# A change to a kernel

A Trainium2 kernel in Tile for eight cores. Each change is traced through the code before it is run; then its result is given, and at the end why.

## The inputs

From the reference program:

~~~python
D_MODEL = 1024
BATCH = 1
SEQ = 1024
DEPTH = 1
HEAD_DIM = 64
ATT_HEADS = 8
ATT_WIDTH = ATT_HEADS * HEAD_DIM
RWKV_HEADS = 8
RWKV_WIDTH = RWKV_HEADS * HEAD_DIM
MIX_WIDTH = ATT_WIDTH + RWKV_WIDTH
D_FF = 2816
N_DIRS = 2
DECAY_LORA = 64
ICLR_LORA = 64
GATE_LORA = 128
DILATED_PATTERNS = ((128, 1), (512, 4), (2048, 16))
ROPE_THETA = 10000.0
NORM_EPS = 1e-6
GN_EPS = 64e-5
ATT_IN = 3 * ATT_WIDTH
RWKV_IN = 3 * RWKV_WIDTH + N_DIRS * DECAY_LORA + N_DIRS * ICLR_LORA + GATE_LORA
IN_WIDTH = ATT_IN + RWKV_IN
kernel_name = "hymba_rwkv7_dilated_macaron_block"
_drawn_inputs = setup_float32
def setup_float32(seed: int = 0) -> dict:
    key = jax.random.key(0)
    keys = iter(jax.random.split(key, 40))
    def rnd(shape, scale):
        return scale * jax.random.normal(next(keys), (DEPTH,) + shape, jnp.float32)
    def gain(shape):
        return 1.0 + rnd(shape, 0.05)
    def unif(shape, lo, hi):
        return jax.random.uniform(next(keys), (DEPTH,) + shape, jnp.float32, lo, hi)
    x = jax.random.normal(next(keys), (BATCH, SEQ, D_MODEL), jnp.float32)
    return {
        "x": x,
        "ffn1_pre_g": gain((D_MODEL,)),
        "ffn1_w_gate": rnd((D_MODEL, D_FF), D_MODEL ** -0.5),
        "ffn1_w_up": rnd((D_MODEL, D_FF), D_MODEL ** -0.5),
        "ffn1_w_down": rnd((D_FF, D_MODEL), D_FF ** -0.5),
        "ffn1_post_g": gain((D_MODEL,)),
        "mix_pre_g": gain((D_MODEL,)),
        "w_in": rnd((D_MODEL, IN_WIDTH), D_MODEL ** -0.5),
        "rwkv_mu_prev": unif((RWKV_IN,), 0.0, 0.5),
        "rwkv_mu_next": unif((RWKV_IN,), 0.0, 0.5),
        "rwkv_w0": unif((N_DIRS, RWKV_WIDTH), -4.0, 1.0),
        "rwkv_w2": rnd((N_DIRS, DECAY_LORA, RWKV_WIDTH), 0.5 * DECAY_LORA ** -0.5),
        "rwkv_a0": rnd((N_DIRS, RWKV_WIDTH), 0.3),
        "rwkv_a2": rnd((N_DIRS, ICLR_LORA, RWKV_WIDTH), 0.5 * ICLR_LORA ** -0.5),
        "rwkv_g2": rnd((GATE_LORA, RWKV_WIDTH), GATE_LORA ** -0.5),
        "rwkv_k_k": 0.85 + rnd((RWKV_WIDTH,), 0.05),
        "rwkv_k_a": gain((RWKV_WIDTH,)),
        "rwkv_r_k": rnd((RWKV_HEADS, HEAD_DIM), 0.1),
        "rwkv_lnx_w": gain((RWKV_WIDTH,)),
        "rwkv_lnx_b": rnd((RWKV_WIDTH,), 0.02),
        "attn_out_g": gain((ATT_WIDTH,)),
        "w_out": rnd((MIX_WIDTH, D_MODEL), MIX_WIDTH ** -0.5),
        "mix_post_g": gain((D_MODEL,)),
        "ffn2_pre_g": gain((D_MODEL,)),
        "ffn2_w_gate": rnd((D_MODEL, D_FF), D_MODEL ** -0.5),
        "ffn2_w_up": rnd((D_MODEL, D_FF), D_MODEL ** -0.5),
        "ffn2_w_down": rnd((D_FF, D_MODEL), D_FF ** -0.5),
        "ffn2_post_g": gain((D_MODEL,)),
    }
def setup_float32(seed=0):
    import zlib
    import numpy as np
    out = dict(_drawn_inputs(seed))
    spreads = {}
    factors = {'rwkv_w2': 4.219,
     'rwkv_k_k': 123.809,
     'rwkv_k_a': 2.857,
     'rwkv_lnx_w': 3.8,
     'rwkv_lnx_b': 23.374,
     'ffn2_post_g': 3.939,
     'attn_out_g': 3.042,
     'rwkv_r_k': 4.221}
    for name, (base, spread) in spreads.items():
        noise = np.random.default_rng([zlib.crc32(name.encode()), seed]).standard_normal(out[name].shape)
        drawn = base * np.exp(spread * noise) if base else spread * noise
        out[name] = __import__('jax').numpy.asarray(drawn.astype(out[name].dtype))
    for name, factor in factors.items():
        out[name] = (out[name] * factor).astype(out[name].dtype)
    return out
def setup_inputs():
    return {k: jnp.asarray(v).astype(jnp.bfloat16) for k, v in setup_float32(0).items()}
~~~

## The kernel

This version passes the check below. Parts that the changes do not touch are left out, as marked.

~~~python
import math
import ml_dtypes
import numpy as np
import concourse.bass as bass
from concourse import mybir
from concourse.libnrt import PhysicalAddress, logical_to_physical_core_id
from concourse.replica_groups import get_dma_mask_from_physical
A = mybir.AluOpType
F = mybir.ActivationFunctionType
X = mybir.AxisListType.X
BF = mybir.dt.bfloat16
F32 = mybir.dt.float32
GRP = [list(range(8))]
D, FF, H, HD, S = 1024, 2816, 8, 64, 1024
ALL = ("core_a", "core_b", "hbm")
CW = math.exp(-0.5)
KAPPA = 1.194731830736173
def _route(arm, src, dst):
    base = arm.logical - arm.logical % 8
    ps, pd = (logical_to_physical_core_id(base + r) for r in (src, dst))
    pa = PhysicalAddress.from_phys(pd)
    return dict(pid=pa.pnc, routing_id=pa.rid, dma_engine_mask=get_dma_mask_from_physical(ps, pd))
def _engines(arm, src, dst):
    return _route(arm, src, dst)["dma_engine_mask"].bit_count()
# ... lines 25 to 78 left out
def kernel(tc, ins, outs):
    nc = tc.nc
    PE, V, ACT, G, SP = nc.tensor, nc.vector, nc.scalar, nc.gpsimd, nc.sync
# ... lines 82 to 86 left out
    EARLY = off['cos'][0]
    from contextlib import ExitStack
    with ExitStack() as top:
# ... lines 90 to 95 left out
        xs2 = wp1.tile([128, 2, D], BF, name="xs2")
# ... lines 97 to 102 left out
        con = cp.tile([128, EARLY], BF, name="con")
        ACT.dma_start(out=con[:, 0:128], in_=cdram[:, 0:128])
        def C(k):
            a, b = off[k]
            return con[:, a:b] if b <= EARLY else con2[:, a - EARLY:b - EARLY]
        mhalf = cp.tile([128, 8], F32, name="mhalf")
        G.memset(mhalf[:], -0.5)
        def gcol(name, eng=SP):
            b = cp.tile([128, 8], BF, name=name + "_gb")
            eng.dma_start(out=b[:], in_=ins[name][0].rearrange("(k p) -> p k", p=128))
            return b
        def grow(name, n=D, pool=cp):
            t = pool.tile([128, n], BF, name=name + "_gr")
            SP.dma_start(out=t[:], in_=ins[name][0:1, :].broadcast_to([128, n]))
            return t
        gp1 = gcol("ffn1_pre_g", ACT)
        gp1f = cp.tile([128, 8], F32, name="gp1f")
        G.tensor_copy(gp1f[:], gp1[:])
        yall = cp.tile([128, 8, 128], BF, name="yall")
        class Ordered:
            def __init__(self, eng):
                self.eng, self.last = eng, None
            def __getattr__(self, name):
                fn = getattr(self.eng, name)
                def call(*a, **k):
                    d_ = fn(*a, **k)
                    if self.last is not None:
                        tc.add_manual_dep(d_.ins, self.last.ins.name, NOSYNC, reason="in order")
                    self.last = d_
                    return d_
                return call
        SYNC = mybir.DependencyInfo(mybir.DependencyClass.Sync, mybir.DependencyReason.DATA)
        NOSYNC = mybir.DependencyInfo(mybir.DependencyClass.NoSync, mybir.DependencyReason.DATA)
        def after(d_, trig):
            tc.add_manual_dep(d_.ins, trig.ins.name, SYNC, reason="collective first")
        def gate(trig):
            g = sp.tile([1, 1], F32, name="gate_t", bufs=4)
            m = G.memset(g[:], 0.0)
            tc.add_manual_dep(m.ins, trig.ins.name, NOSYNC, reason="behind the send")
            return m
        def rstd_of(ss):
            v = sp.tile([128, 1], F32, name="rs_v", bufs=2)
            V.scalar_tensor_tensor(v[:], ss[:, 0:1], 1e-6, ss[:, 1:2], A.add, A.add)
            r = sp.tile([128, 1], F32, name="rs_r", bufs=2)
            G.tensor_tensor(r[:], v[:], mhalf[:, 0:1], A.pow)
            return r
        def warm(alloc, rhs, n):
            t = alloc()
            for _ in range(n):
                PE.matmul(t[:], C("ident"), rhs, start=True, stop=True)
        HH = [slice(0, 512), slice(512, 1024)]
        def sumsq(srcs):
            ss = sp.tile([128, 2], F32, name="ss", bufs=2)
            for i in range(2):
                junk = sp.tile([128, 512], BF, name="junk", bufs=2)
                ACT.activation(junk[:], srcs[i], F.Square, scale=1.0 / 32, accum_out=ss[:, i:i + 1])
            return ss
        def transpose_in(xn, gb, psum, tag):
            hT = []
            for i in range(2):
                pt = psum.tile([128, 4, 128], BF, name="ptr", tag=tag)
                for k in range(4):
                    PE.transpose(pt[:, k, :], xn[i][:, k * 128:(k + 1) * 128], C("ident"))
                t = sp.tile([128, 4, 128], BF, name=f"hT{i}")
                d_ = V.tensor_tensor(t[:], pt[:], gb[:, 4 * i:4 * i + 4].unsqueeze(2).broadcast_to([128, 4, 128]), A.mult)
                hT.append(t)
                evac = d_
            return (lambda k: hT[k // 4][:, k % 4, :]), evac
        def postnorm(pf, gq, src, scale, dst):
            pg, ss = [], sumsq([p[:] for p in pf])
            for i in range(2):
                t = sp.tile([128, 512], F32, name="pn_t", bufs=2)
# ... lines 175 to 179 left out
            def fin(keep, then):
                for i in range(2):
                    d_ = V.scalar_tensor_tensor(keep[:, HH[i]], pg[i][:], r[:], src[:, HH[i]], A.mult, A.add)
                    tc.add_manual_dep(d_.ins, then.ins.name, NOSYNC, reason="the projection first")
            return fin
        wi = wip.tile([128, 8, 3456], BF, name="wi")
# ... lines 186 to 190 left out
        for i, (f0, nf) in enumerate(F1):
            t = wp1.tile([128, 2, 8, nf * 128], BF, name=f"wgu{i}")
            wgu.append(t)
        wd1 = wp1.tile([128, 11, D], BF, name="wd1")
        win = ins["w_in"][0].rearrange("(k p) n -> p k n", p=128)
        prow = cp.tile([16, 128], BF, name="prow")
        G.memset(prow[:], 0.0)
        wbd = cp.tile([128, 2, 128], BF, name="wbd")
        G.memset(wbd[:], 0.0)
        w0r = cp.tile([1, 128], BF, name="w0r")
        g2s = cp.tile([128, 64], BF, name="g2s")
        lnw, lnb, ago = (cp.tile([128, 64], BF, name=n_) for n_ in ("lnw", "lnb", "ago"))
        gpm, gp2 = cp.tile([128, 8], BF, name="gpm"), cp.tile([128, 8], BF, name="gp2")
        gq1 = wp1.tile([128, D], BF, name="gq1")
        on128, on64 = cp.tile([128, 128], BF, name="on128"), cp.tile([64, 1], BF, name="on64")
        on1, onf = cp.tile([1, 128], BF, name="on1"), cp.tile([128, 128], F32, name="onf")
# ... lines 207 to 230 left out
        def load(o_, i_, n=2):
            d_ = SP.dma_start(out=o_, in_=i_)
            for _ in range(min(n, len(small))):
                a_, b_ = small.pop(0)
                SP.dma_start(out=a_, in_=b_)
            return d_
        def load_wi(a_, b_, g=None):
            d_ = load(wi[:, :, a_:b_], win[:, :, a_:b_], 3)
            if g is not None:
                after(d_, g)
# ... lines 241 to 251 left out
        fall = [wp1.tile([128, 512], BF, name=f"fall{i}") for i in range(2)]
        fmine = [wp1.tile([128, 512], BF, name=f"fmine{i}") for i in range(2)]
        h1 = sp.tile([128, D], F32, name="h1")
        with tc.psum_pool(name="f1a", bufs=1) as pfp, tc.psum_pool(name="f1b", bufs=3) as ps:
            hT2 = wp1.tile([128, 8, 2, 128], BF, name="hT2")
            for j in range(2):
                pt = ps.tile([128, 8, 128], BF, name="ptr", tag="gu")
# ... lines 259 to 267 left out
            rdf, rbc = wp1.tile([128, 2, 128], F32, name="rdf"), wp1.tile([128, 2, 128], F32, name="rbc")
            for j in range(2):
                ss = sp.tile([128, 1], F32, name="ss1", bufs=2)
                junk = wp1.tile([128, D], BF, name="junk1", bufs=2)
                ACT.activation(junk[:], xs2[:, j, :], F.Square, scale=1.0 / 32, accum_out=ss[:])
                V.tensor_scalar(ss[:], ss[:], 1e-6, None, A.add)
                r = sp.tile([128, 1], F32, name="rs_r", bufs=2)
                G.tensor_tensor(r[:], ss[:], mhalf[:, 0:1], A.pow)
                V.tensor_scalar(rdf[:, j], C("ident"), r[:], None, A.mult)
            aT = wp1.tile([128, 11, 256], BF, name="aT1")
            gus = []
            for i, (f0, nf) in enumerate(F1):
                for j in range(nf):
                    gu = ps.tile([128, 2, 256], F32, name="gu")
# ... lines 282 to 286 left out
                    if f0 + j == 1:
                        pr = pfp.tile([128, 256], F32, name="pr")
# ... lines 289 to 292 left out
                    for c, gu in gus:
                        gn = wp1.tile([128, 2, 256], F32, name="gn", bufs=2)
                        V.tensor_tensor(gn[:], gu[:], rbc[:].rearrange("p a b -> p (a b)").unsqueeze(1).broadcast_to([128, 2, 256]), A.mult)
                        sl = wp1.tile([128, 256], BF, name="sl", bufs=2)
# ... lines 297 to 299 left out
            pf2 = [[pfp.tile([128, 512], F32, name=f"pf{j}{i}") for i in range(2)] for j in range(2)]
            def down(j, hh, last=True):
                for c in range(11):
                    PE.matmul(pf2[j][hh][:], aT[:, c, 128 * j:128 * j + 128],
                              wd1[:, c, hh * 512:(hh + 1) * 512], start=(c == 0), stop=(c == 10 and last))
            with tc.collective(replica_groups=GRP, shared_outs=[f_[:] for f_ in fall], sems=2, stream="pair") as cc:
# ... lines 306 to 317 left out
                g1 = G.tensor_copy(sp.tile([1, 1], BF, name="gate_b")[:], fmine[1][0:1, 0:1])
# ... lines 319 to 324 left out
            warm(lambda: ps.tile([128, 512], F32, name="wu", tag="gu"), fall[1][:], 15)
            pcp = ps.tile([128, 16], BF, name="pcp", tag="gu")
            PE.transpose(pcp[:], prow[:], con[0:16, 0:16])
            pcol, pcb, cen = cp.tile([128, 16], F32, name="pcol"), cp.tile([128, 16], BF, name="pcb"), cp.tile([128, 5], F32, name="cen")
# ... lines 329 to 334 left out
            omka = cp.tile([128, 1], F32, name="omka")
            G.tensor_scalar(omka[:], kac, -1.0, 1.0, A.mult, A.add)
            dum = sp.tile([1, 1], F32, name="dum")
            hb = [sp.tile([128, 512], BF, name=f"hb{i}") for i in range(2)]
# ... lines 339 to 344 left out
        con2 = ex.tile([128, ncon - EARLY], BF, name="con2")
        mdt = ex.tile([8, 1024], BF, name="mdt")
        everyR = ex2.tile([128, 8, 192], BF, name="everyR")
        everyA = ex.tile([128, 8, 196], BF, name="everyA")
        lall = ex2.tile([128, 8, 3, 130], BF, name="lall")
        mineR = wip.tile([128, 8, 192], BF, name="mineR")
        mineA = wip.tile([128, 8, 196], BF, name="mineA")
        lm = wip.tile([128, 3, 130], BF, name="lm")
        lt_ = wip.tile([128, 384], BF, name="lt_")
        G.memset(lm[:], 0.0)
        qT, kT = ex.tile([128, 1024], BF, name="qT"), ex.tile([128, 1024], BF, name="kT")
        G.memset(mineA[:, :, 192:196], 1.0)
        HF = [slice(0, 64), slice(64, 128)]
# ... lines 358 to 362 left out
        def E(name, shape=(128, 1024), dt=BF):
            pool = ex if name in ("dv", "zv", "sgd", "prod", "AR", "be", "ka", "DC") else ex2
            return pool.tile(list(shape), dt, name=name, tag=dict(tmp="th").get(name, name))
        oPE, oV, oACT, oG = (Ordered(e_) for e_ in (nc.tensor, nc.vector, nc.scalar, nc.gpsimd))
        with tc.psum_pool(name="zps", bufs=7) as zp, tc.psum_pool(name="zpt", bufs=1) as zpt:
            hT, evac = transpose_in(hb, gpm, zp, "zt")
# ... lines 369 to 371 left out
            def zcols(o, n, behind=None):
                zt = zp.tile([128, 512], F32, name="zt")
                for k in range(8):
                    d_ = PE.matmul(zt[:, 0:n], hT(k), wi[:, k, o:o + n], start=(k == 0), stop=(k == 7))
                    if behind is not None and k == 0:
                        tc.add_manual_dep(d_.ins, behind.ins.name, NOSYNC, reason="lora first")
                return zt
            zt = zcols(3072, 384)
            ACT.activation(lt_[:], zt[:, 0:384], F.Copy, scale=rz[:])
            def zpart(zt, o, ks):
                for k in ks:
                    PE.matmul(zt[:], hT(k), wi[:, k, o:o + 512], start=(k == 0), stop=(k == 7))
            def zout(o, dst, on_act, behind=None, zt=None):
                zt = zcols(o, 512, behind) if zt is None else zt
                z3 = zt[:].rearrange("p (c d) -> p c d", d=64)
                if on_act:
                    ACT.activation(dst, z3, F.Copy, scale=rz[:])
                else:
                    V.tensor_scalar(dst, z3, rz[:], None, A.mult)
            zout(1536, mineR[:, :, 0:64], False)
            zl = zpt.tile([128, 3, 128], BF, name="zl")
# ... lines 393 to 399 left out
            with tc.collective(replica_groups=GRP, shared_outs=[everyR[:], lall[:], everyA[:]], sems=3) as cc:
# ... lines 401 to 417 left out
                ZU = lambda shape=(128, 512), dt=F32: zp.tile(list(shape), dt, name="zt")
                tc.no_sync_barrier()
                PE, V, ACT, G = oPE, oV, oACT, oG
                V.tensor_tensor(lall[:, 1:8, :, 1], lall[:, 1:8, :, 1], lall[:, 0:7, :, 129], A.add)
                V.tensor_tensor(lall[:, 0:7, :, 128], lall[:, 0:7, :, 128], lall[:, 1:8, :, 0], A.add)
                th, sgd, sgw, aa = E("th"), E("sgd"), E("sgw", (128, 8, 128)), E("aa")
                zrk, zv = E("zrk", (128, 1026)), E("zv", (64, 1026))
                for t in (zrk, zv):
# ... lines 426 to 428 left out
                ACT.activation(v3(th[:]), lall[:, :, 0, 1:129], F.Tanh)
                for hh in range(2):
                    pl = ZU()
                    PE.matmul(pl[:], wbd[:, 1, :], lall[:, 4 * hh:4 * hh + 4, 1, 1:129], start=True, stop=True)
                    pls.append(pl)
                ACT.activation(aa[:, hs(0)], pls[0][:], F.Sigmoid, bias=a0c)
                for hh in range(2):
                    pl = ZU((128, 4, 128))
                    PE.matmul(pl[:], on1[:], w0r[:].unsqueeze(1).broadcast_to([1, 4, 128]), start=True, stop=False)
                    for i in range(4):
                        PE.matmul(pl[:, i, :], th[:, 512 * hh + 128 * i:512 * hh + 128 * i + 128], wbd[:, 0, :], start=False, stop=(i == 3))
                    ACT.activation(sgw[:, 4 * hh:4 * hh + 4, :], pl[:], F.Sigmoid)
                    if hh == 0:
                        pt = ZU((128, 1024), BF)
                        for i in range(8):
                            PE.transpose(pt[:, 128 * i:128 * i + 128], everyR[:, i, 0:128], C("ident"))
                        V.tensor_copy(zrk[:, 1:1025], pt[:])
                ACT.activation(aa[:, hs(1)], pls[1][:], F.Sigmoid, bias=a0c)
                ACT.activation(v3(sgd[:]), lall[:, :, 2, 1:129], F.Sigmoid)
                pv = zpt.tile([64, 1024], BF, name="zl")
                for i in range(8):
                    PE.transpose(pv[:, 128 * i:128 * i + 128], everyR[:, i, 128:192], C("ident"))
                K2, R2, sqk, kx = E("K2"), E("R2"), E("sqk"), E("kx")
                def taps(u, hh):
                    pk = ZU()
                    for i, j in ((0, 0), (2, 1), (1, 2)):
                        a_ = 512 * hh + (0, 2, 1)[j]
                        PE.matmul(pk[:], dkr[:, u, j], zrk[:, a_:a_ + 512], start=(j == 0), stop=(j == 2))
                    return pk
                EI, Ei, EX = E("EI"), E("Ei"), E("EX")
                kk, kka, kd, tmp = E("kk"), E("kka"), E("kd"), E("tmp")
                AR = E("AR", (128, 16, 2, 64))
                be, ka, prod = E("be"), E("ka"), E("prod")
                pks = [taps(0, hh) for hh in range(2)]
                for hh in range(2):
                    V.tensor_copy(K2[:, hs(hh)], pks[hh][:])
                    ACT.activation(sqk[:, hs(hh)], K2[:, hs(hh)], F.Square, scale=kkc)
                G.tensor_scalar(tmp[:], aa[:], kac, omka[:], A.mult, A.add)
                V.tensor_scalar(kx[:], K2[:], kkc, None, A.mult)
                pss = ZU((128, 8))
                zk = ZU()
                zpart(zk, 512, range(4))
                for i in range(8):
                    PE.matmul(pss[:, i:i + 1], sqk[0:64, 128 * i:128 * i + 128], on64[:], start=True, stop=True)
                ssm, rdg = E("ssm", (128, 8), F32), E("rdg", (128, 8, 128))
                V.tensor_scalar(ssm[:], pss[:], 1e-24, None, A.max)
                for hh in range(2):
                    q4 = slice(4 * hh, 4 * hh + 4)
                    G.tensor_tensor(ssm[:, q4], ssm[:, q4], mhalf[:, q4], A.pow)
                V.tensor_tensor(kd[:], K2[:], tmp[:], A.mult)
                pd = []
                for q in range(4):
                    pl = ZU((128, 2, 2, 128))
                    for i in range(2):
                        for dd in range(2):
                            PE.matmul(pl[HF[dd], i].rearrange("p a b -> p (a b)"), sgw[:, 2 * q + i, HF[dd]], C("u%d" % dd), start=True, stop=True)
                    ACT.activation(v3(EX[:])[:, 2 * q:2 * q + 2], pl[:, :, 1], F.Exp, scale=-CW)
                    pd.append(pl)
                for q, pl in enumerate(pd):
                    ACT.activation(v3(EI[:])[:, 2 * q:2 * q + 2], pl[:, :, 0], F.Exp, scale=-CW)
                    ACT.activation(v3(Ei[:])[:, 2 * q:2 * q + 2], pl[:, :, 0], F.Exp, scale=CW)
                rinv = []
                for hh in range(2):
                    pk = taps(1, hh)
                    q4 = slice(4 * hh, 4 * hh + 4)
                    V.tensor_tensor(rdg[:, q4], bc("ident", 4), ssm[:, q4].unsqueeze(2).broadcast_to([128, 4, 128]), A.mult)
                    V.tensor_copy(R2[:, hs(hh)], pk[:])
                    pl = ZU()
                    PE.matmul(pl[:], on128[:], rdg[:, q4, :], start=True, stop=True)
                    rinv.append(pl)
                zpart(zk, 512, range(4, 8))
                zout(512, mineA[:, :, 64:128], True, zt=zk)
                DC = E("DC", (128, 16), F32)
                c8 = [slice(0, 8), slice(8, 16)]
                for hh in range(2):
                    h_, c_ = hs(hh), c8[hh]
                    V.tensor_tensor(kk[:, h_], kx[:, h_], rinv[hh][:], A.mult)
                    V.tensor_tensor(kka[:, h_], kk[:, h_], aa[:, h_], A.mult)
                    V.tensor_tensor(AR[:, c_, 0, :], c16(kk[:])[:, c_], c16(EX[:])[:, c_], A.mult)
                    V.tensor_tensor(be[:, h_], kka[:, h_], Ei[:, h_], A.mult)
                    V.tensor_tensor(AR[:, c_, 1, :], c16(R2[:])[:, c_], c16(EI[:])[:, c_], A.mult)
                zout(1024, mineA[:, :, 128:192], True)
                V.tensor_tensor(ka[:], kd[:], Ei[:], A.mult)
                V.tensor_copy(zv[:, 1:1025], pv[:])
                V.tensor_copy(DC[0:64], c16(EI[0:64])[:, :, 63])
                V.tensor_copy(DC[64:128], c16(EI[64:128])[:, :, 0])
                cc.remote_dma_broadcast_einops(everyA[:], mineA[:], remote_sem=r3, rearrange="R p S f -> S p R f")
                for t in (qT, kT):
                    G.memset(t[64:128, :], 0.0)
                G.memset(kT[64:72, :], 1.0)
                G.tensor_tensor(prod[:], R2[:], kd[:], A.mult)
                trig = gate(cc.last_trigger)
                PE, V, ACT, G = nc.tensor, nc.vector, nc.scalar, nc.gpsimd
                cc.wait_inc(r3, 16, acquire=[everyA[:]])
        ex2s.close()
        wins.close()
        pre = top.enter_context(tc.sbuf_pool(name="pre", bufs=1, side="right", reuse_waits="tile"))
        G2 = [(0, 4), (4, 4), (8, 4), (12, 4), (16, 6)]
        s2g = ins["ffn2_w_gate"][0].rearrange("(k p) n -> p k n", p=128)
        s2u = ins["ffn2_w_up"][0].rearrange("(k p) n -> p k n", p=128)
        s2d = ins["ffn2_w_down"][0].rearrange("(c p) n -> p c n", p=128)
        gqm, gq2 = grow("mix_post_g", pool=pre), grow("ffn2_post_g", pool=pre)
        wo = pre.tile([128, 8, D], BF, name="wo_t")
        for s_ in range(2):
            d_ = SP.dma_start(out=wo[64 * s_:64 * s_ + 64], in_=ins["w_out"][0][512 * s_:512 * s_ + 512, :].rearrange(
                "(c d) n -> d c n", d=64))
            after(d_, trig)
        w2 = []
        def load_gu(i, pool, trig):
            f0, nf = G2[i]
            t = pool.tile([128, 2, 8, nf * 128], BF, name=f"w2gu{i}")
            for u, sr in enumerate((s2g, s2u)):
                after(SP.dma_start(out=t[:, u], in_=sr[:, :, f0 * 128:(f0 + nf) * 128]), trig)
            w2.append(t)
        NPRE = 3
        for i in range(NPRE):
            load_gu(i, pre, trig)
        with ExitStack() as mx:
            bp = mx.enter_context(tc.sbuf_pool(name="bp", bufs=1, reuse_waits="tile"))
            pu = mx.enter_context(tc.psum_pool(name="pu", bufs=4))
            pa = mx.enter_context(tc.psum_pool(name="pa", bufs=2))
            py = mx.enter_context(tc.psum_pool(name="py", bufs=1))
            TAG = dict(
                       lg="t2", osq="t1", WU="Nr", base="Xb", ysq="Kt", Ys="t3", oa="t3",  rdg="f", prod="f", aa="g",
                       X0="X", X1="X", X2="X", X3="X", X4="X", X5="X", Y1="Y", Y2="Y", Y3="Y", Y4="Y",
                       Rc="R", R1="R", R2i="R", R3="R", R4="R", R5="R")
            def B(name, shape=(128, 1024), dt=BF):
                t = TAG.get(name, name)
                return bp.tile(list(shape), dt, name=name, tag=t, bufs=2 if t in "XYR" else 1)
            def U(shape=(128, 512), dt=F32):
                return pu.tile(list(shape), dt, name="u", tag="u")
            def PA(shape=(128, 512), dt=F32):
                return pa.tile(list(shape), dt, name="pa", tag="pa")
            def mm(o, l, r, start=True, stop=True):
                PE.matmul(o, l, r, start=start, stop=stop)
            def each(fn, per, evac):
                nb = 512 // per
                for b in range(16 // nb):
                    pw = U((128, nb, per))
                    for c in range(nb):
                        for dd in range(2):
                            fn(pw[HF[dd], c, :], HF[dd], b * nb + c)
                    evac(pw, slice(b * nb, (b + 1) * nb))
            o_b = off["bias"][0] - EARLY
            junk2 = B("junk2", (128, 512))
            nm, nm2 = B("nm", (128, 8), F32), B("nm2", (128, 2, 8), F32)
            P = B("P", (128, 8, 1024))
            max_todo = [(a_, b_) for a_ in range(8) for b_ in range(2)]
            exp_todo = [(a_, b_) for b_ in range(2) for a_ in range(8)]
            def att_max(n):
                for _ in range(n):
                    qt, hh = max_todo.pop(0)
                    s_ps = PA()
                    PE.matmul(s_ps[:], qT[:, 128 * qt:128 * qt + 128], kT[:, hs(hh)], start=True, stop=True)
                    y0 = o_b + 896 - 128 * qt + 512 * hh
                    V.tensor_tensor_reduce(junk2[:], s_ps[:], con2[:, y0:y0 + 512], 1.0, -1e30, A.add, A.max,
                                           nm2[:, hh, qt:qt + 1])
                if not max_todo:
                    V.tensor_tensor(nm[:], nm2[:, 0], nm2[:, 1], A.max)
                    nmb = B("nmb", (128, 8))
                    V.tensor_copy(nmb[:], nm[:])
                    pm = PA((8, 128), BF)
                    PE.transpose(pm[:], nmb[:], C("ident"))
                    V.tensor_tensor(v3(qT[64:72]), pm[:].unsqueeze(1).broadcast_to([8, 8, 128]), v3(mdt[:]), A.mult)
            def att_exp(n):
                for _ in range(min(n, len(exp_todo))):
                    kt, hh = exp_todo.pop(0)
                    sT = PA()
                    y0 = o_b + 896 - 128 * kt + 512 * hh
                    PE.matmul(sT[:], C("ident"), con2[:, y0:y0 + 512], start=True, stop=False)
                    PE.matmul(sT[:], kT[:, 128 * kt:128 * kt + 128], qT[:, hs(hh)], start=False, stop=True)
                    ACT.activation(P[:, kt, hs(hh)], sT[:], F.Exp, scale=0.125 / KAPPA)
            fl = lambda ap: ap.rearrange("p u t -> p (u t)")
            MT, NT, Nr = B("MT", (128, 16, 128)), B("NT", (128, 16, 128)), B("Nr", (128, 16, 128))
            each(lambda o, p, c: mm(o, be[p, cs(c)], fl(AR[p, c])), 128,
                 lambda pw, s_: V.tensor_tensor(MT[:, s_, :], pw[:], bc("mm", 4), A.mult))
            xi = []
            Xn = B("X0", (128, 16, 64))
            each(lambda o, p, c: mm(o, AR[p, c, 0, :], be[p, cs(c)]), 64,
                 lambda pw, s_: xi.append(V.tensor_tensor(Xn[:, s_, :], pw[:], bc("mx", 8), A.mult)))
            def evn(pw, s_):
                ACT.activation(Nr[:, s_, :], pw[:], F.Copy)
                G.tensor_tensor(NT[:, s_, :], Nr[:, s_, :], bc("mn", 4), A.mult)
            each(lambda o, p, c: mm(o, ka[p, cs(c)], fl(AR[p, c])), 128, evn)
            qk4 = everyA[:, :, 0:128].rearrange("p r (u f) -> p r u f", f=32)
            t1, t2 = B("t1"), B("t2")
            t1i = V.tensor_tensor(v3(t1[:]), everyA[:, :, 0:128], v3(C("cos")), A.mult)
            tc.add_manual_dep(t1i.ins, xi[-1].ins.name, NOSYNC, reason="rwkv first")
            t24 = t2[:].rearrange("p (r u f) -> p r u f", u=4, f=32)
            sn4 = C("sin").rearrange("p (r u f) -> p r u f", u=4, f=32)
            for e in range(2):
                G.tensor_tensor(t24[:, :, e::2, :], qk4[:, :, 1 - e::2, :], sn4[:, :, e::2, :], A.mult)
            V.tensor_tensor(t1[:], t1[:], t2[:], A.add)
            for u, dst in enumerate((qT, kT)):
                pt = PA((64, 1024), BF)
                for i in range(8):
                    PE.transpose(pt[:, 128 * i:128 * i + 128], t1[:, 128 * i + 64 * u:128 * i + 64 * u + 64], C("ident"))
                if u:
                    ACT.activation(dst[0:64], pt[:], F.Copy)
                else:
                    V.tensor_copy(dst[0:64], pt[:])
            Vt, vtk = B("Vt", (128, 16, 64)), B("vtk", (128, 8, 64))
            for b in range(2):
                pw = U((128, 8, 64))
                for c in range(8):
                    for dd in range(2):
                        for j in range(3):
                            o = 64 * (8 * b + c) + (0, 2, 1)[j]
                            mm(pw[HF[dd], c, :], zv[:, o:o + 64], dv[:, j], j == 0, j == 2)
                ACT.activation(Vt[:, 8 * b:8 * b + 8], pw[:], F.Copy)
                att_max(1)
            pw = U((128, 8, 64))
            for i in range(8):
                for j in range(3):
                    o = 128 * i + (0, 2, 1)[j]
                    mm(pw[:, i, :], zv[:, o:o + 128], dv[:, j], j == 0, j == 2)
            ACT.activation(vtk[:], pw[:], F.Copy)
            def tok(src, dst, dve):
                pw = U((128, 16, 64), BF)
                for c in range(16):
                    for dd in range(2):
                        PE.transpose(pw[HF[dd], c, :], src(HF[dd], c), C("i64")[HF[dd]])
                if dve:
                    V.tensor_copy(dst, pw[:])
                else:
                    ACT.activation(dst, pw[:], F.Copy)
            AZ, Bt, Kt = B("AZ", (128, 16, 2, 64)), B("Bt", (128, 16, 64)), B("Kt", (128, 16, 64))
            tok(lambda p, c: AR[p, c, 0, :], AZ[:, :, 0, :], True)
            att_max(2)
            tok(lambda p, c: be[p, cs(c)], Bt[:], False)
            att_max(2)
            tok(lambda p, c: ka[p, cs(c)], Kt[:], True)
            b8 = lambda ap: ap.unsqueeze(2).broadcast_to([128, 8, 64])
            f8 = lambda ap: ap.unsqueeze(1).broadcast_to([128, 8, 64])
            pg_ = PA((128, 8, 64))
            for i in range(8):
                PE.matmul(pg_[:, i, :], sgd[:, 128 * i:128 * i + 128], g2s[:], start=True, stop=True)
            gate = B("gate", (128, 8, 64))
            ACT.activation(gate[:], pg_[:], F.Copy)
            pb_ = PA((128, 8))
            for i in range(8):
                PE.matmul(pb_[:, i:i + 1], prod[:, 128 * i:128 * i + 128], pcb[:, 13:14], start=True, stop=True)
            bon = B("bon", (128, 8), F32)
            V.tensor_scalar(bon[:], pb_[:], 0.5, None, A.mult)
            base, lg = B("base", (128, 8, 64), F32), B("lg", (128, 8, 64), F32)
            G.tensor_tensor(base[:], vtk[:], b8(bon[:]), A.mult)
            G.tensor_tensor(base[:], base[:], f8(lnb[:]), A.add)
            G.tensor_tensor(base[:], base[:], gate[:], A.mult)
            G.tensor_tensor(lg[:], gate[:], f8(lnw[:]), A.mult)
            ymine = B("ymine", (128, 8, 128))
            Ys, ysq, st = B("Ys", (128, 8, 64), F32), B("ysq", (128, 8, 64), F32), B("st", (128, 4, 8), F32)
            def group_norm(g):
                yp = Yp[g]
                q4 = slice(4 * g, 4 * g + 4)
                s0, s1, s2, s3 = (st[:, i, q4] for i in range(4))
                ys, yq = Ys[:, q4], ysq[:, q4]
                b4 = lambda ap: ap.unsqueeze(2).broadcast_to([128, 4, 64])
                if g == 0:
                    pick, ys_, b4_ = (lambda t: t[:, 2:6]), ys, b4(s2)
                else:
                    x2 = lambda ap: ap.rearrange("p (x a) d -> p x a d", a=2)
                    pick, ys_, b4_ = (lambda t: x2(t)[:, 0::3]), x2(ys), x2(b4(s2))
                ACT.activation(yq, yp[:], F.Square, scale=0.125)
                V.tensor_reduce(s0, yp[:], X, A.add)
                V.tensor_scalar(s0, s0, 1.0 / 64, None, A.mult)
                V.tensor_reduce(s1, yq, X, A.add)
                V.tensor_tensor(s3, s0, s0, A.mult)
                V.tensor_tensor(s1, s1, s3, A.subtract)
                V.tensor_scalar(s1, s1, 0.0, 64e-5, A.max, A.add)
                G.tensor_tensor(s2, s1, mhalf[:, q4], A.pow)
                V.tensor_tensor(ys, yp[:], b4(s0), A.subtract)
                V.tensor_tensor(ys_, ys_, pick(lg[:]), A.mult)
                V.tensor_tensor(ys_, ys_, b4_, A.mult)
                V.tensor_tensor(pick(ymine[:, :, 64:128]), ys_, pick(base[:]), A.add)
            Rc = B("Rc", (128, 16, 64))
            V.tensor_tensor(Rc[:], MT[:, :, 0:64], bc("i64", 16), A.add)
            Yap, Xap = (lambda p, c: MT[p, c, 0:64]), (lambda p, c: Xn[p, c, :])
            for i in range(1, 6):
                X2 = B(f"X{i}", (128, 16, 64))
                each(lambda o, p, c: mm(o, Yap(p, c), Xap(p, c)), 64,
                     lambda pw, s_: ACT.activation(X2[:, s_, :], pw[:], F.Copy))
                if i < 5:
                    Y2 = B(f"Y{i}", (128, 16, 64))
                    each(lambda o, p, c: mm(o, Xap(p, c), Yap(p, c)), 64,
                         lambda pw, s_: ACT.activation(Y2[:, s_, :], pw[:], F.Copy))
                    Yap = lambda p, c, Y2=Y2: Y2[p, c, :]
                Xap = lambda p, c, X2=X2: X2[p, c, :]
                Rn = B("R2i" if i == 2 else f"R{i}", (128, 16, 64))
                each(lambda o, p, c: mm(o, Xap(p, c), Rc[p, c, :]), 64,
                     lambda pw, s_: V.tensor_tensor(Rn[:, s_, :], pw[:], Rc[:, s_, :], A.add))
                Rc = Rn
                att_max(2)
            each(lambda o, p, c: mm(o, NT[p, c, 0:64], Vt[p, c, :]), 64,
                 lambda pw, s_: ACT.activation(AZ[:, s_, 1, :], pw[:], F.Copy, scale=-1.0))
            att_exp(2)
            WU = B("WU", (128, 16, 2, 64))
            each(lambda o, p, c: mm(o, Rc[p, c, :], fl(AZ[p, c])), 128,
                 lambda pw, s_: ACT.activation(WU[:, s_].rearrange("p c u t -> p c (u t)"), pw[:], F.Copy))
            att_exp(2)
            PT, Q = B("PT", (128, 16, 64)), B("Q", (128, 16, 64), F32)
            each(lambda o, p, c: mm(o, WU[p, c, 0, :], Bt[p, c, :]), 64,
                 lambda pw, s_: V.tensor_tensor(PT[:, s_, :], bc("i64", 8), pw[:], A.subtract))
            def qf(o, p, c):
                mm(o, Kt[p, c, :], Vt[p, c, :], True, False)
                mm(o, Bt[p, c, :], WU[p, c, 1, :], False, True)
            each(qf, 64, lambda pw, s_: V.tensor_tensor(Q[:, s_, :], pw[:], DC[:, s_].unsqueeze(2).broadcast_to([128, 8, 64]), A.mult))
            att_exp(2)
            GT = B("GT", (128, 16, 64))
            each(lambda o, p, c: mm(o, WU[p, c, 0, :], MT[p, c, 64:128]), 64,
                 lambda pw, s_: V.tensor_tensor(GT[:, s_, :], AR[:, s_, 1, :], pw[:], A.subtract))
            Sa = B("Sa", (128, 16, 64))
            V.memset(Sa[0:64, 0, :], 0.0)
            V.memset(Sa[64:128, 15, :], 0.0)
            Yp = [py.tile([128, 4, 64], F32, name=f"Yp{i}") for i in range(2)]
            def yout(c):
                j = c // 2
                pos = (0, j - 2) if 2 <= j < 6 else (1, j if j < 2 else j - 4)
                o = Yp[pos[0]][64 * (c % 2):64 * (c % 2) + 64, pos[1], :]
                mm(o, NT[:, c, 64:128], Vt[:, c, :], True, False)
                mm(o, MT[:, c, 64:128], WU[:, c, 1, :], False, False)
                mm(o, GT[:, c, :], Sa[:, c, :], False, True)
            oa, osq = B("oa", (128, 8, 64), F32), B("osq", (128, 8, 64), F32)
            rd, st2 = B("rd", (128, 8), F32), B("st2", (128, 2, 8), F32)
            def att_out(b):
                po = PA((128, 4, 65))
                for j in range(4):
                    qt = 4 * b + j
                    for kt in range(8):
                        PE.matmul(po[:, j, :], P[:, kt, 128 * qt:128 * qt + 128], everyA[:, kt, 128:193], start=(kt == 0), stop=(kt == 7))
                V.reciprocal(rd[:, 4 * b:4 * b + 4], po[:, :, 64])
                V.tensor_tensor(oa[:, 4 * b:4 * b + 4, :], po[:, :, 0:64],
                                rd[:, 4 * b:4 * b + 4].unsqueeze(2).broadcast_to([128, 4, 64]), A.mult)
                q4 = slice(4 * b, 4 * b + 4)
                s0, s1 = st2[:, 0, q4], st2[:, 1, q4]
                ACT.activation(osq[:, q4], oa[:, q4], F.Square)
                V.tensor_reduce(s0, osq[:, q4], X, A.add)
                V.tensor_scalar(s0, s0, 1.0 / 64, 1e-6, A.mult, A.add)
                G.tensor_tensor(s1, s0, mhalf[:, q4], A.pow)
                V.tensor_tensor(oa[:, q4], oa[:, q4], ago[:].unsqueeze(1).broadcast_to([128, 4, 64]), A.mult)
                V.tensor_tensor(ymine[:, q4, 0:64], oa[:, q4], s1.unsqueeze(2).broadcast_to([128, 4, 64]), A.mult)
            for i in range(15):
                for dd in range(2):
                    p, c, n = (HF[0], i, i + 1) if dd == 0 else (HF[1], 15 - i, 14 - i)
                    pc = U((128, 64))
                    mm(pc[p, :], PT[p, c, :], Sa[p, c, :])
                    V.scalar_tensor_tensor(Sa[p, n, :], pc[p, :], DC[p, c:c + 1], Q[p, c, :], A.mult, A.add)
                if i >= 7:
                    yout(i + 1 if i < 14 else 15)
                    yout(14 - i)
                if i == 11:
                    group_norm(0)
                att_exp(1)
                if i in (5, 13):
                    att_out(i // 8)
            warm(PA, Sa[:, 8:16, :], 20)
            group_norm(1)
            with tc.collective(replica_groups=GRP, shared_outs=[yall[:]], sems=1) as cc:
                (r1,) = cc.sems
                cc.remote_dma_broadcast_einops(yall[:], ymine[:], remote_sem=r1, rearrange="R p S f -> S p R f")
                trig = cc.last_trigger
                cc.wait_inc(r1, 16, acquire=[yall[:]])
        exs.close()
        with tc.sbuf_pool(name="wp2", bufs=1, reuse_waits="tile") as wp2:
            for i in range(NPRE, len(G2)):
                load_gu(i, wp2, trig)
            wd2 = wp2.tile([128, 22, D], BF, name="wd2")
            for hh in range(2):
                for o in range(0, 22, 11):
                    after(SP.dma_start(out=wd2[:, o:o + 11, HH[hh]], in_=s2d[:, o:o + 11, HH[hh]]), trig)
            h2 = sp.tile([128, D], F32, name="h2")
            with tc.psum_pool(name="ops", bufs=1) as op:
                yT = []
                for i in range(2):
                    pt = op.tile([128, 4, 128], BF, name=f"pty{i}")
                    for c in range(4):
                        PE.transpose(pt[:, c, :], yall[:, 4 * i + c, :], C("ident"))
                    t = sp.tile([128, 4, 128], BF, name=f"hT{i}")
                    if i:
                        V.tensor_copy(t[:], pt[:])
                    else:
                        ACT.activation(t[:], pt[:], F.Copy)
                    yT.append(t)
                po = [op.tile([128, 512], F32, name=f"po{i}") for i in range(2)]
                for hh in range(2):
                    for c in range(8):
                        PE.matmul(po[hh][:], yT[c // 4][:, c % 4, :], wo[:, c, hs(hh)], start=(c == 0), stop=(c == 7))
                hb = [sp.tile([128, 512], BF, name=f"hb{i}") for i in range(2)]
                keep = postnorm(po, gqm, h1, 1.0, hb)
            with tc.psum_pool(name="f2a", bufs=1) as pfp, tc.psum_pool(name="f2b", bufs=4) as ps:
                hT, evac = transpose_in(hb, gp2, ps, "gu")
                r = rstd_of(sumsq([t[:] for t in hb]))
                ACT.activation(dum[:], r[0:1, :], F.Silu)
                keep(h2, evac)
                rdf = wp2.tile([128, 128], F32, name="rdf")
                V.tensor_scalar(rdf[:], C("ident"), r[:], None, A.mult)
                rbc = wp2.tile([128, 128], F32, name="rbc")
                aT = wp2.tile([128, 22, 128], BF, name="aT2")
                for i, (f0, nf) in enumerate(G2):
                    for j in range(0, nf, 2):
                        gu = ps.tile([128, 2, 2, 128], F32, name="gu")
                        for u in range(2):
                            for jj in range(2):
                                for k in range(8):
                                    PE.matmul(gu[:, u, jj, :], w2[i][:, u, k, (j + jj) * 128:(j + jj + 1) * 128], hT(k),
                                              start=(k == 0), stop=(k == 7))
                        if i + j == 0:
                            pr = ps.tile([128, 128], F32, name="pr", tag="gu")
                            PE.matmul(pr[:], onf[:], rdf[:], start=True, stop=True)
                            V.tensor_copy(rbc[:], pr[:])
                        gn = wp2.tile([128, 2, 2, 128], F32, name="gn", bufs=2)
                        V.tensor_tensor(gn[:], gu[:], rbc[:].unsqueeze(1).unsqueeze(1).broadcast_to([128, 2, 2, 128]), A.mult)
                        sl = wp2.tile([128, 2, 128], BF, name="sl2", bufs=2)
                        ACT.activation(sl[:], gn[:, 0], F.Silu)
                        G.tensor_tensor(aT[:, f0 + j:f0 + j + 2, :], sl[:], gn[:, 1], A.mult)
                pf = [pfp.tile([128, 512], F32, name=f"pf{i}") for i in range(2)]
                for hh in range(2):
                    for c in range(22):
                        PE.matmul(pf[hh][:], aT[:, c, :], wd2[:, c, hs(hh)], start=(c == 0), stop=(c == 21))
                ob = [sp.tile([128, 512], BF, name=f"hb{i}") for i in range(2)]
                postnorm(pf, gq2, h2, 0.5, ob)
        with tc.sbuf_pool(name="fin", bufs=1) as fp:
            oall = [fp.tile([128, 8, 512], BF, name=f"oall{i}") for i in range(2)]
            with tc.collective(replica_groups=GRP, shared_outs=[o[:] for o in oall], sems=2) as cc:
                for arm in tc.SwitchCoreId([mybir.EngineType.Pool, mybir.EngineType.SP], n=128):
                    me = arm.logical % 8
                    for i in range(2):
                        cc.remote_dma(oall[i][:, me, :], ob[i][:], remote_sem=cc.sems[i], **_route(arm, me, 0))
                    if me == 0:
                        for i in range(2):
                            cc.wait_inc(cc.sems[i], sum(_engines(arm, r, 0) for r in range(8)), acquire=[oall[i][:]])
                        for i in range(2):
                            SP.dma_start(out=out[0].rearrange("(r p) n -> p r n", p=128)[:, :, hs(i)], in_=oall[i][:])
~~~

## The check

Each version is built for the chip and then run in the instruction-level simulator with its race detector on. The run must end, and the outputs must be finite and agree with the reference within bounds. A version can fail by a data race, a semaphore race, a deadlock, NaN or inf, wrong values, a read of memory that it has not written, or a refusal by the build. The simulator fills memory that was never written with NaN and refuses most reads of bytes that still belong to an earlier tile. Tile gives a tile its slot at its first write; tiles of one tag take their slots in the order in which the code first writes them, while other ready work may be reordered; a deadlock over slots is found when the kernel is built. The race detector takes semaphore waits and drains, with what follows from them, as order. Queue order serves between TensorE's matmuls and transposes, except in the row-tile case below; on another engine it does not order a compute instruction's write after an earlier compute instruction's read, whatever the distance. It also counts as data races, when nothing orders them, two engines on one PSUM bank and 32-partition quadrant, reads included; two matmuls from different row tiles of one tiling mode into one bank and quadrant; and two Pool instructions in which different Q7 cores both read or both write the same 16 partitions, the cores being counted from each operand's start partition. A wait on an engine's compute instruction covers its earlier compute instructions. Most reads of SBUF or PSUM bytes last written under another tensor's name are refused, padding included.

## Change 1, to the kernel above

~~~diff
--- before.py
+++ after.py
@@ -543,6 +543,7 @@
         NPRE = 3
         for i in range(NPRE):
             load_gu(i, pre, trig)
+        PE, V, ACT, G = oPE, oV, oACT, oG
         with ExitStack() as mx:
             bp = mx.enter_context(tc.sbuf_pool(name="bp", bufs=1, reuse_waits="tile"))
             pu = mx.enter_context(tc.psum_pool(name="pu", bufs=4))
@@ -787,6 +788,7 @@
                 cc.remote_dma_broadcast_einops(yall[:], ymine[:], remote_sem=r1, rearrange="R p S f -> S p R f")
                 trig = cc.last_trigger
                 cc.wait_inc(r1, 16, acquire=[yall[:]])
+        PE, V, ACT, G = nc.tensor, nc.vector, nc.scalar, nc.gpsimd
         exs.close()
         with tc.sbuf_pool(name="wp2", bufs=1, reuse_waits="tile") as wp2:
             for i in range(NPRE, len(G2)):
~~~

### Trace

1. The diff has two hunks, neither of which alters a shape, bank, semaphore, tag or index.
   - Hunk 1, after the `load_gu(i, pre, trig)` loop: `PE, V, ACT, G = oPE, oV, oACT, oG`. Every later compute call on those names, through pools `bp`, `pu`, `pa`, `py`, goes through the `Ordered` wrappers.
   - Hunk 2, after the `yall` collective: the four names return to the raw engines before `exs.close()`.

2. What does the wrapper add? `call` runs the method and then `tc.add_manual_dep(d_.ins, self.last.ins.name, NOSYNC, reason="in order")`. Each Vector instruction of the section must be placed behind the previous one in code order, and likewise for PE, ACT and G. `each`, `mm`, `att_out`, `group_norm` and `warm` are closures over the names in `kernel`, so they see the rebinding. The edge is NoSync and removes no existing wait.

3. Are the calls legal through the wrapper? The methods used are `matmul`, `transpose`, `tensor_tensor`, `activation`, `memset`, `reciprocal` and similar. `call` returns `d_`, so `xi.append(V.tensor_tensor(...))` and `t1i.ins` keep working. SP and `cc` calls are not wrapped. The edge from `t1i` to `xi[-1]` points backwards in code order and agrees with the chain. `oV.last` starts at the earlier `V.tensor_copy(DC[64:128], ...)`, which is also backwards. No cycle arises from these edges alone.

4. A chain in code order can still clash with slots: does any tag hand its slot to a second tile while the first has accessors later in the code? For tags with `bufs=2`, tag X: X0 is read by the X1 and Y1 products of trip 1, and X2 takes its slot in trip 2, after both. At trip 5, X5 takes X3's slot, whose last readers are in trip 4. R: R2i takes the slot of `Rc`, last read by the evacuation of R1. Y: Y3 follows the last use of Y1. These nest properly.

5. Single-slot tags: `WU="Nr"`: `Nr` is last read by `G.tensor_tensor(NT...)`, long before WU is written. `lg="t2"`: t2 ends at `V.tensor_tensor(t1[:], t1[:], t2[:], A.add)`. `osq="t1"`: t1 ends at the q/k transposes. `ysq="Kt"`: Kt ends in `qf`, before the scan. All close because each old tile is finished earlier in code order.

6. Tag `t3` has two tiles, `Ys="t3", oa="t3"`, and `bufs=2 if t in "XYR" else 1` gives one slot, since "t3" is not in "XYR". Their accesses by scan trip:
   - i = 5: `att_out(0)`, `V.tensor_tensor(oa[:, 0:4, :], ...)`, the first write of `oa`; it takes the slot.
   - i = 11: `group_norm(0)`, `V.tensor_tensor(ys, yp[:], b4(s0), A.subtract)`, the first write of `Ys`.
   - i = 13: `att_out(1)`, `V.tensor_tensor(oa[:, 4:8, :], ...)`, then the ACT Square, the `ago` multiply and the `ymine` multiply, all touching `oa`.
   - after trip 14: `group_norm(1)` touches `Ys[:, 4:8]`.

7. Can `Ys` be written at its place in the chain? The slot comes free only when every accessor of `oa` is done, trip 13 included. Before the change, Vector instructions of `att_out(1)` could be placed ahead of the `Ys` write: they need P, `everyA`, `po`, `rd` and `ago`, nothing from `group_norm(0)`. Afterwards the chain on `oV` runs: `Ys` write (i = 11), rest of `group_norm(0)`, scan updates for i = 12 and 13, `V.reciprocal(rd[:, 4:8], ...)`, `oa[:, 4:8]` write. So the `Ys` write waits for the release of `oa`, that release waits for the `oa` write of trip 13, and that write waits behind the `Ys` write. The cycle is closed.

8. Would handing the slot over in the other order rescue it? If `Ys` held it first, the `oa` write at i = 5 would wait for `group_norm(1)`, which the chain puts later. That is a cycle too.

9. Other places, briefly: in `att_out`, `po` from `pa` (2 slots) is released by its `oa` write in the same call; the `pu` tiles are each evacuated right after their matmuls in code order. Hunk 2 lifts the order only after the cycle, so it does not break it. No bytes change owner and no wait is dropped, so races and wrong data have no source here.

10. Weighing: the slot cycle on `t3` depends on neither timing nor data and is met while the build allocates slots, before any simulation. The forecast is a deadlock found by the build, with the first write of `Ys` in `group_norm(0)` unable to get its slot.

Verdict before the run: it deadlocks (chance of passing: 3 in 100).

### Result

The version deadlocked.

~~~text
concourse.bass_interp.DeadlockException: Deadlock detected!
Tile Ys_1898 (needed by I-2901, InstTensorTensor from kernel.py::128) is waiting for a slot of tag 't3' of pool 'bp' (bufs=1); all of that tag's slots are held by oa_2706.
If the tiles on a line above must be live at the same time, raise bufs= for their tag or give some of them another tag.
Core 0, ins I-2902, InstTensorTensor from kernel.py::128 deadlocked waiting for instruction I-2901, InstTensorTensor from kernel.py::128 to complete in instruction I-2902
Core 0, ins I-2903, InstTensorTensor from kernel.py::128 deadlocked waiting for instruction I-2902, InstTensorTensor from kernel.py::128 to complete in instruction I-2903
Core 0, ins I-2916, InstMatmult from kernel.py::1
~~~

## Trying a fix

Step 7 found it: `Ys_1898`, needed by I-2901, waits for 't3' (bufs=1), held by `oa_2706`; the message is cut at I-2916. `oa` needs a slot free by code order. Tag X offers two of 2048 bytes, whose users end in trip 5, and costs no space.

~~~diff
--- before.py
+++ after.py
@@ -551,5 +551,5 @@
             py = mx.enter_context(tc.psum_pool(name="py", bufs=1))
             TAG = dict(
-                       lg="t2", osq="t1", WU="Nr", base="Xb", ysq="Kt", Ys="t3", oa="t3",  rdg="f", prod="f", aa="g",
+                       lg="t2", osq="t1", WU="Nr", base="Xb", ysq="Kt", Ys="t3", oa="X",  rdg="f", prod="f", aa="g",
                        X0="X", X1="X", X2="X", X3="X", X4="X", X5="X", Y1="Y", Y2="Y", Y3="Y", Y4="Y",
                        Rc="R", R1="R", R2i="R", R3="R", R4="R", R5="R")
~~~

`oa` is first written in `att_out(0)`, after every reader of X4 and X5 in code order, so its slot wait points backwards; `Ys` then has t3 alone. The float32 `oa` and the bfloat16 X tiles both take 2048 bytes, so the space total stands. The other shared tags and the PSUM slots also hand over backwards. What remains is a hidden fault from the fixed placement. Chance of passing: 90 in 100.

The patched version passed the check.

The run confirms that with `oa` in tag X the build orders the whole section and the outputs hold; the patched version was not run on a chip. The patch cures the fault for the check, keeps both hunks of the change and adds no slot. What it costs is one more wait: `oa` now also waits for the last use of an earlier X tile. The printed code shows no other place to mend. Hunk 2 was not tested alone.

## Why change 1 failed

The deciding rule is that a slot passes to the next tile of its tag only after the last use of the tile that holds it, while tiles of one tag are first written in code order. The message shows the slot and its holder, and the section on the check gives the order of first writes. The chain on `oV` puts the `oa` write of trip 13 behind the `Ys` write of trip 11, while the slot wait asks for the reverse. Before the change no chain tied Vector instructions to code order here, so the scheduler could place the Vector work of `att_out(1)` before the first write of `Ys`, and with one slot it must have, since that version passes. The exponentials that `att_out(1)` needs are all issued by i = 9 (6 before the scan, 10 in it).

On a chip. The build stops while the instructions are being ordered, so no program exists and nothing reaches a chip.

The trace in hindsight. The forecast was right, and steps 6 and 7 decided it. Step 8 considers an order that the first-write rule already excludes, since `oa` is written first.

To carry over. When a change forces each engine's instructions into code order, list every tag with fewer slots than tiles and check that the old tile's last use comes before the new tile's first write in code order. Interleaved uses that free scheduling could untangle become a cycle where the forced order or the data leads from the new tile's first write to a later use of the old tile; a late use that nothing ties to that write does not.
